# A change to a kernel

A Trainium2 kernel in raw Bass. Each change is traced through the code before it is run; then its result is given, and at the end why.

## The inputs

From the reference program:

~~~python
D_MODEL = 1024
BATCH = 1
SEQ = 512
DEPTH = 2
HEAD_DIM = 64
ROPE_THETA = 10000.0
EPS = 1e-6
NEG_INF = -1e30
Q_BLOCK = 128
MLA_HEADS = 8
MLA_Q_RANK = 256
MLA_KV_RANK = 128
MLA_NOPE_DIM = 64
MLA_ROPE_DIM = 32
MLA_V_DIM = 64
DIL_PATTERNS = ((128, 1), (512, 4), (2048, 16))
DIL_HEADS_PER_GROUP = 4
DIL_HEADS = DIL_HEADS_PER_GROUP * len(DIL_PATTERNS)
BAND_BLOCK = 128
NA_HEADS = 8
NA_KH = 8
NA_KW = 16
GRID_W = 64
N_BRANCH = 3
D_FF = -(-(8 * D_MODEL) // (3 * 256)) * 256
A_COLS = MLA_Q_RANK + MLA_KV_RANK + MLA_ROPE_DIM
B_COLS = 3 * DIL_HEADS * HEAD_DIM
C_COLS = 3 * NA_HEADS * HEAD_DIM
G_COLS = N_BRANCH * D_MODEL
IN_COLS = A_COLS + B_COLS + C_COLS + G_COLS
IN_SPLITS = (MLA_Q_RANK, MLA_Q_RANK + MLA_KV_RANK, A_COLS, A_COLS + B_COLS, A_COLS + B_COLS + C_COLS)
A_OUT = MLA_HEADS * MLA_V_DIM
B_OUT = DIL_HEADS_PER_GROUP * HEAD_DIM
C_OUT = NA_HEADS * HEAD_DIM
ATTN_W = D_MODEL // 2
N_Q_HEADS = ATTN_W // HEAD_DIM
N_KV_HEADS = N_Q_HEADS // 4
def setup_inputs(seed=0):
    out = dict(first_inputs(seed))
    for name, value in second_inputs(seed + 1).items():
        if name != "x":
            out[name + "_2"] = value
    return out
def setup_inputs(seed=0):
    import zlib
    import numpy as np
    out = dict(_drawn_inputs(seed))
    spreads = {}
    factors = {'g_mix': 8.0,
     'g_q': 8.0,
     'g_kv': 8.0,
     'rpb': 4.804,
     'g_ffn': 5.306,
     'g_final': 5.468,
     'b_ada_2': 8.0,
     'q_gain_2': 8.0,
     'k_gain_2': 8.0,
     'ln_b_2': 3.899}
    for name, (base, spread) in spreads.items():
        noise = np.random.default_rng([zlib.crc32(name.encode()), seed]).standard_normal(out[name].shape)
        drawn = base * np.exp(spread * noise) if base else spread * noise
        out[name] = __import__('jax').numpy.asarray(drawn.astype(out[name].dtype))
    for name, factor in factors.items():
        out[name] = (out[name] * factor).astype(out[name].dtype)
    return out
~~~

## The kernel

This version passes the check below. Parts that the changes do not touch are left out, as marked.

~~~python
from contextlib import ExitStack, contextmanager
import numpy as np
import concourse.bass as bass
from concourse import mybir
F32 = mybir.dt.float32
F32R = mybir.dt.float32r
ALU = mybir.AluOpType
ACT = mybir.ActivationFunctionType
AX_X = mybir.AxisListType.X
P = 128
T = 512
D = 1024
DC = D // P
# ... lines 14 to 53 left out
class Count:
    def __init__(self, start=0):
        self.base, self.k = start, 0
    def next(self, n=1):
        self.k += n
        return self.base + self.k
    def now(self):
        return self.base + self.k
# ... lines 62 to 64 left out
        before = [(c.base, c.k) for c, _ in counts]
# ... lines 66 to 72 left out
def build(nc, d):
    ctx = ExitStack()
    with ctx:
# ... lines 76 to 85 left out
        TILE = 4 * T
# ... lines 87 to 94 left out
        s32 = at("s32", [P, DC, T], scr)
# ... lines 96 to 103 left out
        cvu = at("cvu", [P, T], scr + 9 * TILE)
# ... lines 105 to 140 left out
        tmp = [pt_flat[:, i * T:(i + 1) * T] for i in range(3)]
        pt_3 = at("pt_3", [P, 768], scr + 3 * TILE)
        slots_b = [pt[:, 0, :], pt[:, 1, :], pt_3[:]]
        slots_a = [*tmp, at("pt_a", [P, T], y_at + 12 * TILE)[:]]
# ... lines 145 to 165 left out
        var = own("var", [P, 40])
        std = own("std", [P, 40])
        rs = own("rs", [P, 40])
        nt = own("nt", [P, 40])
        negmax = own("negmax", [P, 4])
        den = own("den", [P, 2, 8])
        rden = own("rden", [P, 8])
        one = own("one", [P, 1])
        inv = own("inv", [P, 2], F32R)
        inv_d, inv_p = inv[:, 0:1].bitcast(F32), inv[:, 1:2].bitcast(F32)
        dummy = own("dummy", [P, 16])
        rdens = own("rdens", [P, T])
        out_b, out_c = rdens[:, B_HEADS * HD:], flat[:, 4 * C_WIN:]
        ps = [ctx.enter_context(nc.psum_tensor(f"ps{b}", [P, T], F32)) for b in range(8)]
        def sem(name):
            return ctx.enter_context(nc.semaphore(name))
        landed = [sem(f"landed{s}") for s in range(2)]
        hi_made = sem("hi_made")
        half_split = [sem(f"half_split{s}") for s in range(2)]
        split = [sem(f"split{s}") for s in range(2)]
# ... lines 186 to 191 stand in the diff
        sq_ready = sem("sq_ready")
        sum_ready = sem("sum_ready")
        mean_done = sem("mean_done")
        pair_ready = sem("pair_ready")
        nsum_done = sem("nsum_done")
        var_ready = sem("var_ready")
        std_ready = sem("std_ready")
        rs_ready = sem("rs_ready")
        rsb_done = sem("rsb_done")
        hn_ready = sem("hn_ready")
        hhi_ready = sem("hhi_ready")
        h_ready = sem("h_ready")
        rsb_ready = sem("rsb_ready")
        gl_ready = sem("gl_ready")
        silu_ready = sem("silu_ready")
        ff_ready = sem("ff_ready")
        ln_ready = sem("ln_ready")
        post_done = sem("post_done")
        fin_done = sem("fin_done")
        c_ready = sem("c_ready")
# ... lines 212 to 287 left out
        def _(sp):
            split_n = [Count(), Count()]
            ud_n, ada_n = [Count(1), Count(1)], [Count(), Count()]
            ln_n, kv_n, rope_n = Count(), Count(), Count()
# ... lines 292 to 376 left out
                        load(s, d["w_out"][lay, 2 * j + (2 + s)])
                for s in range(2):
                    ud_n[s].next(4)
            for c in range(0, DC, 2):
                sp.wait_ge(ln_ready, ln_n.next(2))
                sp.dma_start(d["out"][:, c:c + 2], x[:, c:c + 2]).then_inc(out_done, 16)
            sp.wait_ge(out_done, 16 * (DC // 2))
        @block.gpsimd
        def _(pool):
            land_n, hi_n = [Count(), Count()], Count()
            done_n = [Count(), Count()]
            step_n, sq_n, ln_n, s_n = Count(), Count(), Count(), Count()
            def cut(s, cols=UNIT):
                pool.wait_ge(landed[s], land_n[s].next(16))
                n = done_n[s].next()
                for first, free, made in ((0, half_used[s], half_split[s]), (HALF, unit_done[s], split[s])):
                    r = slice(first, first + cols // 2)
                    pool.wait_ge(free, n)
                    pool.tensor_tensor(whi[:, s, r], raw[:, s, r], one[:, 0:1].to_broadcast([P, cols // 2]),
                                       ALU.mult).then_inc(hi_made, 1)
# ... lines 397 to 402 stand in the diff
                    if third == 2:
                        pool.wait_ge(s_done, s_n.now() + NQB * B_HEADS)
                    for c in range(first, end):
                        s = c % 2
                        factor = cvec[:, c:c + 1].to_broadcast([P, UNIT])
                        pool.wait_ge(landed[s], land_n[s].next(16))
                        if c == 0:
                            pool.tensor_tensor(acc, raw[:, s, :], factor, ALU.mult).then_inc(ada_used[s], 1)
                        else:
                            pool.tensor_tensor(raw[:, s, :], raw[:, s, :], factor, ALU.mult).then_inc(ada_step, 1)
                            pool.wait_ge(ada_step, step_n.next())
                            pool.tensor_tensor(acc, acc, raw[:, s, :], ALU.add).then_inc(ada_used[s], 1)
            def pair_sums(src, ready, count):
                for c in range(0, DC - 2, 2):
# ... lines 417 to 422 stand in the diff
                        cut(s, cols)
            pool.wait_ge(dve_step, 1)
            with repeat(pool, DEPTH, [(land_n[0], (UNITS_1[0] + 12) * 16), (land_n[1], (UNITS_1[1] + 12) * 16),
                                      (done_n[0], UNITS_1[0]), (done_n[1], UNITS_1[1]),
                                      (hi_n, 2 * sum(UNITS_1)), (step_n, 3 * (DC - 1)), (s_n, 80)]):
                pairs(B_TILES + 1)
                cut(0)
                cut(1, DC * HD)
                pairs(B_TILES // 2)
                cut(0)
                cut(1)
                pool.wait_ge(in_tab, 16 * N_TAB)
                ada(((0, 0, DC), (1, 0, EARLY_ADA)))
                cut(0)
                ada(((1, EARLY_ADA, DC), (2, 0, DC)))
                s_n.next(80)
                pairs(6)
                with repeat(pool, DC // 2, [(land_n[0], 80), (land_n[1], 80), (done_n[0], 5), (done_n[1], 5),
                                            (hi_n, 20)]):
                    for e in range(2):
                        for k in range(5):
                            cut((5 * e + k) % 2, UNIT if k < 4 else 2 * P)
                pairs(DC // 2)
                for part, n in enumerate(FF_PARTS):
                    pairs(n)
                    pairs(DC // 2, n * P)
            sq_n.next(SQ_1)
            for lay in range(DEPTH):
# ... lines 451 to 461 stand in the diff
            free_n = [Count(), Count()]
            ada_n = [Count(), Count()]
            sum_n, rs_n, h_n, pair_n, gl_n = Count(), Count(), Count(), Count(), Count()
            fin_n, c_n, cs_n, tr_n, nope_n = Count(), Count(), Count(), Count(), Count()
            p_n, pt_n, on_n, y_n, nm_n, mod_n = Count(), Count(), Count(), Count(), Count(), Count()
            pr_n, mg_n, kv_n, bs_n, kz_n, rb_n = Count(), Count(), Count(), Count(), Count(), Count()
            qn_n, qs_n, chu_n, dft_n, fou_n, y2_n, ex_n = Count(), Count(), Count(), Count(), Count(), Count(), Count()
            rd_n, odd_n, va_n = Count(), Count(), Count()
            def tiles(bank, s, n, moving, rest, m=P, half=None, each=None, halfway=None):
                out = ps[bank][0:m, :]
                per = n // 2 if half is None else n
                for c in range(n):
                    part, k = (c // per, c % per) if half is None else (half, c)
                    w = slice(part * HALF + k * m, part * HALF + (k + 1) * m)
                    if each:
                        pe.wait_ge(*each(c))
                    if halfway and c == per:
                        halfway()
                    if k == 0:
                        pe.wait_ge((half_split, split)[part][s], split_n[s].now())
# ... lines 482 to 529 left out
            def spread(vals, col, bank):
                for blk in range(NQB):
                    last = nc.tensor.matmul(ps[bank][:, blk * P:(blk + 1) * P],
                                            vals[:, col + blk:col + blk + 1].to_broadcast([P, P]), ident,
# ... lines 534 to 541 left out
            def attention(n_heads, scores, value, chunks, ring, slots, banks, o_banks, r_bank, o_read=None, between=None,
# ... lines 543 to 575 left out
                def reciprocals(qb):
# ... lines 577 to 579 left out
                    for hh in range(n_heads):
                        half = slice(HD * (hh % 2), HD * (hh % 2) + HD)
                        last = nc.tensor.matmul(ps[r_bank][half, hh // 2 * P:(hh // 2 + 1) * P],
                                                rden[:, hh:hh + 1].to_broadcast([P, HD]), ident, start=True, stop=True)
# ... lines 584 to 624 left out
            for _ in range(WARM):
                nc.tensor.matmul(ps[2][:], inv[:, 0:1].to_broadcast([P, P]), inv[:, 0:1].to_broadcast([P, T]),
                                 start=True, stop=True)
            with repeat(pe, DEPTH, [(split_n[0], UNITS_1[0]), (split_n[1], UNITS_1[1]), (free_n[0], 55), (free_n[1], 55),
# ... lines 629 to 646 left out
                def v_units(pairs_of_v, starts, banks, outputs=None, fill=lambda k: None, bank_read=lambda: None):
                    def turn_v(s):
# ... lines 649 to 651 left out
                        for c, k0 in enumerate(starts):
                            last = nc.tensor.transpose(ps[banks[c // 4]][:, c % 4 * P:(c % 4 + 1) * P],
                                                       tmp[s][:, k0:k0 + P], ident)
                        last.then_inc(post_done, 1)
                    free_v = [Count(), Count()]
# ... lines 657 to 833 left out
            sq_n = Count(SQ_1)
            def keep_clock(passes):
                for _ in range(passes):
                    nc.tensor.matmul(ps[2][:], inv[:, 0:1].to_broadcast([P, P]), y[:, 0, :], start=True, stop=True)
# ... lines 838 to 843 left out
            def mean_of(parts, bank, column=inv_d, between=()):
                for i, (part, sm, count) in enumerate(parts):
                    if i < len(between):
                        keep_clock(between[i])
                    pe.wait_ge(sm, count)
                    last = nc.tensor.matmul(ps[bank][:], column.to_broadcast([P, P]), part, start=(i == 0),
                                            stop=(i == len(parts) - 1))
                last.then_inc(mean_done, 1)
            def norm_of_squares(between):
                parts = chunk_sums(lnsq, sq_ready, sq_n)
                for i, (part, sm, count) in enumerate(parts):
                    if i < len(between):
                        keep_clock(between[i])
                    sums = token_sums([part], bank=4, waits=[(sm, count)], first=(i == 0), last=(i == len(parts) - 1))
                sums.then_inc(nsum_done, 1)
                keep_clock(6)
                pe.wait_ge(rs_ready, rs_n.next())
                spread(rs, 0, 7).then_inc(rsb_done, 1)
            ln_n = Count()
            for lay in range(DEPTH):
                h_hi, h_lo = h[:, 0:DC], h[:, DC:2 * DC]
                if lay == 0:
                    for c in range(DC):
                        if c == DC - 1:
                            keep_clock(8)
                        pe.wait_ge(h_ready, h_n.next())
                        nc.tensor.matmul(ps[5][:], inv[:, 0:1].to_broadcast([P, P]), h_hi[:, c, :], start=(c == 0), stop=False)
                        last = nc.tensor.matmul(ps[5][:], inv[:, 0:1].to_broadcast([P, P]), h_lo[:, c, :], start=False,
                                                stop=(c == DC - 1))
                    last.then_inc(mean_done, 1)
# ... lines 874 to 879 left out
                keep_clock(6)
# ... lines 881 to 903 left out
                def q_spread(t):
                    for blk in range(NQB):
                        for e in range(2):
                            col = 10 * blk + 2 * t + e
                            last = nc.tensor.matmul(ps[2 + t % 2][HD * e:HD * e + HD, blk * P:(blk + 1) * P],
                                                    rs[:, col:col + 1].to_broadcast([P, HD]), ident,
# ... lines 910 to 947 left out
                attention(8, g_scores, full_values(v2, lambda hh: (hh // 4) * HD), NQB, ring_3, tmp, (2, 3, 4), (7, 1), 5,
# ... lines 949 to 958 left out
                pe.wait_ge(in_fmix, ex_n.next(16))
                for t in range(2):
                    pe.wait_ge(fou_ready, fou_n.next())
                    nc.tensor.matmul(ps[2 + t][:], fmix[:, t, :], fou[:, t, :],
                                     start=True, stop=True).then_inc(mix_done, 1)
                y2_n.next(4)
                others = chunk_by_chunk(y2_done, y2_n, 4)
                y_hi, y_lo = y[:, 0:DC], y[:, DC:2 * DC]
                unit(0, DC, y_hi, y_lo, each=lambda c: (y_ready, y_n.now()) if c < 4 else others(c - 4))
                unit(1, DC, y_hi, y_lo)
                mean_of([(x[:, 0, :], bank_free[0], free_n[0].now() + 1)], 5, inv_p)
                pairs(DC // 2 - 1, DC, y_hi, y_lo)
                pe.wait_ge(sum_ready, sum_n.next())
                nc.tensor.matmul(ps[5][:], inv_d.to_broadcast([P, P]), tmp[2], start=True, stop=False)
                token_sums([tmp[2]], bank=4, last=False)
                pe.wait_ge(sum_ready, sum_n.next())
                token_sums([lnsq[:, 0]], bank=6, last=False)
                pe.wait_ge(bank_free[1], free_n[1].now() + 1)
                nc.tensor.matmul(ps[5][:], inv_d.to_broadcast([P, P]), x[:, DC - 1, :], start=False,
                                 stop=True).then_inc(mean_done, 1)
                token_sums([x[:, DC - 1, :]], bank=4, first=False)
                pe.wait_ge(sq_ready, sq_n.next(DC))
                token_sums([lnsq[:, DC - 1]], bank=6, first=False).then_inc(nsum_done, 1)
                keep_clock(7)
                pe.wait_ge(rs_ready, rs_n.next())
                spread(rs, 0, 7).then_inc(rsb_done, 1)
        @block.scalar
        def _(act):
            ud_n = [Count(1), Count(1)]
            free_n = [Count(1), Count(1)]
            var_n, hn_n, fin_n, post_n, gl_n, ff_n = Count(), Count(), Count(), Count(), Count(3), Count()
            proj_n, c_n = Count(), Count()
            nm_n, t_n, on_n, r_n = Count(), Count(), Count(), Count()
            m_n, kv_n = Count(), Count()
            tok_n, y2_n, mod_n = Count(), Count(), Count()
            def copy_out(s, dst, src, scale=1.0, func=ACT.Copy, m=P):
                act.wait_ge(unit_done[s], ud_n[s].next())
                nc.scalar.activation(dst, src, func, scale=scale).then_inc(bank_free[s], 1)
            def root(cols, first=0):
                act.wait_ge(var_ready, var_n.next())
                nc.scalar.activation(std[:, first:first + cols], var[:, first:first + cols], ACT.Sqrt).then_inc(std_ready, 1)
            def lead_of(c, gain):
                nc.scalar.activation(h[:, c, :], x[:, c, :], ACT.Copy, scale=gain[:, c:c + 1]).then_inc(hhi_ready, 1)
            def squared(c):
                nc.scalar.activation(s32[:, c, :], x[:, c, :], ACT.Square).then_inc(sq_ready, 1)
            def next_input(gain):
                for c in range(DC):
# ... lines 1006 to 1008 left out
            def attention(n_heads, cols, src, move_pt, y_out, ring, slots, r_bank, gated=False, between=None, group=2):
# ... lines 1010 to 1019 left out
                for i in range(n + 2):
# ... lines 1021 to 1025 left out
                    if i < n and (i % 2 == 1 if gated else move_pt):
                        act.wait_ge(t_done, t_0 + i + 1)
                        first = (6, 0)[i % 2] if chunks <= 4 else 6
                        if chunks > 4:
                            nc.scalar.activation(slots[i % len(slots)][:, 4 * P:cols], ps[0][:, 0:cols - 4 * P], ACT.Copy)
                        nc.scalar.activation(slots[i % len(slots)][:, 0:min(chunks, 4) * P], ps[first][:, 0:min(chunks, 4) * P],
                                             ACT.Copy).then_inc(odd_pt_ready if gated else pt_ready, 1)
                    if i + ahead < n:
                        expo(i + ahead)
                    if (i > 0 and i % n_heads == 0) if group == 2 else (i < n and i % n_heads == n_heads - 1):
                        r_n.next()
                        if not gated:
                            act.wait_ge(r_done, r_n.now())
                            nc.scalar.activation(rdens[:, 0:n_heads * HD], ps[r_bank][:, 0:n_heads * HD],
                                                 ACT.Copy).then_inc(r_got, 1)
                    if i > 1 and (i - 1) % n_heads == 0:
                        dst, srcy = y_out((i - 1) // n_heads - 1, 0)
                        act.wait_ge(on_ready, on_n.next())
                        nc.scalar.activation(dst, srcy, ACT.Copy).then_inc(yhi_ready, 1)
# ... lines 1045 to 1060 left out
            with repeat(act, DEPTH, [(ud_n[0], UNITS_1[0]), (ud_n[1], UNITS_1[1]), (free_n[0], 55), (free_n[1], 55), (var_n, 3),
                                     (post_n, 10), (fin_n, 22), (proj_n, 8), (c_n, 3), (kv_n, KV_STEPS - 1), (nm_n, 80),
                                     (t_n, 80), (on_n, 12), (r_n, 12), (gl_n, 3 * DC), (m_n, DC), (ff_n, FF_TILES)]):
                def rope_tiles(scale, times):
                    with repeat(act, times, [(ud_n[0], 1), (ud_n[1], 1), (fin_n, 2)]):
                        for s in range(2):
                            act.wait_ge(fin_done, fin_n.next())
                            act.wait_ge(unit_done[s], ud_n[s].next())
                            for half in range(4):
                                to, frm = 32 * half, 32 * (half ^ 1)
                                last = nc.scalar.activation(ps[4 + s][to:to + 32, :], ps[s][frm:frm + 32, :], ACT.Copy,
                                                            scale=scale)
                            last.then_inc(swapped[s], 1)
                def v_copies(times, parts):
                    with repeat(act, times, [(post_n, 2)]) as j:
                        for s in range(2):
                            act.wait_ge(post_done, post_n.next())
                            for bank, to in parts(bass.ds(P * (2 * j + s), P)):
                                n = to.shape[1]
                                last = nc.scalar.activation(to, ps[bank][:, 0:n * P].rearrange("p (c e) -> p c e", e=P), ACT.Copy)
# ... lines 1081 to 1084 left out
                def latent(u):
                    act.wait_ge(unit_done[u % 2], ud_n[u % 2].next())
                    nc.scalar.activation(c3[:, u, :], ps[u % 2][:], ACT.Copy)
# ... lines 1088 to 1091 left out
                def lead(src, to, halves):
                    for hh in range(B_HEADS):
                        r = slice(HD * (hh % 2), HD * (hh % 2) + HD)
                        for other in range(halves):
                            half = (hh + other) % 2
                            last = nc.scalar.activation(y[HD * half:HD * half + HD, to + hh, :], src[r, hh // 2, :], ACT.Copy)
# ... lines 1098 to 1111 left out
                def latents_and_v():
                    v_copies(3, lambda cols: [(7, vb_[:, :, cols])])
                    for u in range(3):
                        act.wait_ge(c_ready, c_n.next())
                        nc.scalar.activation(c3_hi[:, u, :], c3[:, u, :], ACT.Copy).then_inc(c3hi_ready, 1)
                attention(B_HEADS, 768, lambda i: ring_b[i % 3], True, y_block(Y_B, 2, b_order, [out_b]), ring_b, slots_b, 1,
                          between=latents_and_v)
                for i, bank in ((2, 3), (3, 4), (6, 7), (7, 1)):
                    act.wait_ge(proj_done, proj_n.now() + i + 1)
                    pair = i % 2 + i // 4 * 2
                    nc.scalar.activation(qa_[0:NOPE, 2 * pair, :], ps[bank][0:NOPE, :], ACT.Copy)
                    nc.scalar.activation(qa_[0:NOPE, 2 * pair + 1, :], ps[bank][NOPE:P, :], ACT.Copy).then_inc(nope_got, 1)
                proj_n.next(8)
                for pair in range(K_PAIRS):
                    bank = (0, 2, 3, 4)[pair]
                    act.wait_ge(kv_done, kv_n.next())
                    nc.scalar.activation(ka_[0:NOPE, 2 * pair, :], ps[bank][0:NOPE, :], ACT.Copy, scale=A_SCALE)
                    nc.scalar.activation(ka_[0:NOPE, 2 * pair + 1, :], ps[bank][NOPE:P, :], ACT.Copy,
# ... lines 1130 to 1133 left out
                nc.scalar.activation(va_[:, NQB - 1, :], ps[1][:], ACT.Copy).then_inc(kv_got, 1)
# ... lines 1135 to 1141 left out
                with repeat(act, DC // 2, [(ud_n[0], 5), (ud_n[1], 5), (gl_n, 6), (m_n, 2)]) as j:
                    for e in range(2):
# ... lines 1144 to 1149 left out
                        nc.scalar.activation(mg[:, bass.ds(2 * j + e, 1), :].rearrange("p a t -> p (a t)"), tmp[e],
                                             ACT.Copy).then_inc(mhi_ready, 1)
# ... lines 1152 to 1156 left out
                for part, n in enumerate(FF_PARTS):
                    with repeat(act, n, [(ud_n[0], 1), (ud_n[1], 1), (free_n[0], 1), (free_n[1], 1), (ff_n, 1)]) as j:
# ... lines 1159 to 1161 left out
                        nc.scalar.activation(prob[:, 0, 0:T], tmp[1], ACT.Silu).then_inc(silu_ready, 1)
                        free_n[1].next()
                        act.wait_ge(ff_ready, ff_n.next())
                        nc.scalar.activation(y[:, bass.ds(j, 1), :].rearrange("p a t -> p (a t)"), tmp[0],
                                             ACT.Copy).then_inc(mhi_ready, 1)
# ... lines 1167 to 1171 left out
            for lay in range(DEPTH):
                for k in range(DC):
                    act.wait_ge(hn_ready, hn_n.next())
                    c = FIRST_ORDER[k] if lay == 0 else k
                    nc.scalar.activation(lnsq[:, k, :], s32[:, c, :], ACT.Square).then_inc(sq_ready, 1)
# ... lines 1177 to 1180 left out
                for c in range(DC):
                    act.wait_ge(hn_ready, hn_n.next())
                    nc.scalar.activation(h[:, c, :], s32[:, c, :], ACT.Identity,
                                         bias=mod_all[:, lay, c:c + 1]).then_inc(hhi_ready, 1)
                for t, bank in enumerate((2, 3, 0, 1, 0)):
                    act.wait_ge(unit_done[t % 2], ud_n[t % 2].next())
                    nc.scalar.activation(qk2[:, t, :], ps[bank][:], ACT.Copy)
# ... lines 1188 to 1195 left out
                def lead(t):
                    act.wait_ge(fin_done, fin_n.next() + 2)
                    for g in range(2):
                        r = slice(HD * g, HD * g + HD)
                        if t < 4:
                            last = nc.scalar.activation(q_parts[2 * t + g][r, :], qk2[r, t, :], ACT.Copy)
                        else:
                            for half in range(2):
                                last = nc.scalar.activation(k_lead[g][HD * half:HD * half + HD, :], qk2[r, t, :], ACT.Copy)
# ... lines 1205 to 1210 left out
                def split_y2(t):
                    act.wait_ge(y2_ready, y2_n.next())
                    nc.scalar.activation(y[:, 4 + t, :], (cvy, ytmp, cvu, cvy)[t][:], ACT.Copy).then_inc(y2hi_ready, 1)
                for t in range(2):
                    split_y2(t)
                gate(7)
                def g_out(qb, rest):
                    return (y[:, 8 * rest:8 * rest + 4, qb * P:(qb + 1) * P],
                            out_g[:].rearrange("p (f q) -> p f q", q=P))
                attention(8, T, lambda i: ps[2 + i % 3][:], False, g_out, ring_3, tmp, 5, gated=True)
                for t in range(2):
                    act.wait_ge(tok_done, tok_n.next())
                    nc.scalar.activation(odd[:, t, :], ps[4 + t][:, 0:HALF_T], ACT.Copy).then_inc(odd_ready, 1)
                for t in range(2, 4):
                    split_y2(t)
                for s in range(2):
                    ud_n[s].next(DC // 2)
                    free_n[s].next(11)
                for m in range(DC):
                    act.wait_ge(bank_free[m % 2], free_n[m % 2].next())
# ... lines 1231 to 1236 stand in the diff
                    nc.scalar.activation(x[:, c, :], s32[:, c, :], ACT.Identity,
                                         bias=v2_all[:, lay, 32 + c:33 + c]).then_inc(ln_ready, 1)
        @block.vector
        def _(dve):
            st_n = Count(1)
            ud_n = [Count(1), Count(1)]
            free_n = [Count(1), Count(1)]
            nsum_n, std_n, rsb_n, hhi_n, rb_n = Count(), Count(), Count(), Count(), Count()
            post_n, proj_n, ch_n, fin_n = Count(10 * DEPTH), Count(), Count(), Count()
            s_n, t_n, o_n, p_n, r_n, yhi_n, bias_n = Count(), Count(), Count(), Count(), Count(), Count(), Count()
            adone_n, sq_n, pair_n, ln_n = Count(), Count(), Count(), Count()
            sig_n, mhi_n, mg_n, pr_n, ir_n, si_n = Count(), Count(), Count(), Count(3), Count(), Count()
            swap_n, turned_n = [Count(), Count()], Count()
            got_n, kv_n, chd_n = Count(), Count(), Count()
            qb_n, odd_n, mix_n, y2hi_n, qhi_n, bl_n = Count(), Count(), Count(), Count(), Count(), Count()
            def step(instruction):
                instruction.then_inc(dve_step, 1)
                dve.wait_ge(dve_step, st_n.next())
            def roots(cols, first=0, signal=True):
                r = slice(first, first + cols)
                dve.wait_ge(std_ready, std_n.next())
                step(nc.vector.reciprocal(rs[:, r], std[:, r]))
                step(nc.vector.tensor_tensor(nt[:, r], rs[:, r], rs[:, r], ALU.mult))
                step(nc.vector.scalar_tensor_tensor(out=nt[:, r], in0=nt[:, r], scalar=-0.5,
# ... lines 1261 to 1263 left out
                last.then_inc(rs_ready, 1) if signal else step(last)
# ... lines 1265 to 1276 left out
            def rest(c, gain):
                dve.wait_ge(hhi_ready, hhi_n.next())
                nc.vector.scalar_tensor_tensor(out=h[:, DC + c, :], in0=x[:, c, :], scalar=gain[:, c:c + 1],
                                               in1=h[:, c, :].bitcast(F32), op0=ALU.mult, op1=ALU.subtract).then_inc(h_ready, 1)
            def square(c):
                dve.wait_ge(sq_ready, sq_n.next())
                if c > 0:
                    to = sq_sum[:] if c == DC - 1 else s32[:, 0, :]
                    added = nc.vector.tensor_tensor(to, s32[:, 0, :], s32[:, c, :], ALU.add)
                    added.then_inc(sum_ready, 1) if c == DC - 1 else step(added)
# ... lines 1287 to 1294 left out
            def attention(n_heads, cols, maximum, move_pt, y_out, ring, slots, o_banks, out, r_bank, gated=False, between=None,
# ... lines 1296 to 1307 left out
                for i in range(n + 3):
# ... lines 1309 to 1329 left out
                    if block_end:
                        if gated:
                            dve.wait_ge(r_done, r_n.next())
                            step(nc.vector.tensor_tensor(rdens[:].rearrange("p (f q) -> p f q", q=P),
# ... lines 1334 to 1341 left out
                    if i > 2 and (i - 2) % n_heads == 0:
# ... lines 1343 to 1345 left out
                        nc.vector.tensor_tensor(lo_, src, hi_.bitcast(F32), ALU.subtract).then_inc(y_ready, 1)
            nc.vector.memset(one[:], 1.0).then_inc(dve_step, 1)
            nc.vector.memset(inv_d, 1.0 / D)
# ... lines 1349 to 1359 left out
            nc.vector.tensor_reduce(sq_sum[:], s32[:].rearrange("p c t -> p t c"), AX_X, ALU.add).then_inc(sum_ready, 1)
            with repeat(dve, DEPTH, [(st_n, STEPS_1), (ud_n[0], UNITS_1[0]), (ud_n[1], UNITS_1[1]), (free_n[0], 55), (free_n[1], 55),
# ... lines 1362 to 1364 left out
                step(nc.vector.tensor_copy(v1[:], v1_all[:, bass.ds(lay, 1), :].rearrange("p a v -> p (a v)")))
                step(nc.vector.tensor_copy(gnext[:], v1_all[:, bass.ds(lay + 1, 1), 0:DC].rearrange("p a v -> p (a v)")))
# ... lines 1367 to 1369 left out
                for i in range(2):
                    step(nc.vector.tensor_tensor(rope[:, i, :], rope[:, i, :], rsb[:], ALU.mult))
                nc.vector.memset(dummy[:, 13:14], 0.0)
                def b_rope(dst, first, times, scale=1.0):
                    with repeat(dve, times, [(free_n[0], 1), (free_n[1], 1), (swap_n[0], 1), (swap_n[1], 1),
                                             (turned_n, 2)]) as j:
                        for s in range(2):
                            dve.wait_ge(swapped[s], swap_n[s].next())
                            nc.vector.scalar_tensor_tensor(out=tmp[s], in0=ps[s][:], scalar=scale, in1=rope[:, 0, :],
# ... lines 1379 to 1383 left out
                            nc.vector.tensor_tensor(to, ps[4 + s][:].rearrange("p (i f) -> p i f", f=4),
                                                    tmp[s].rearrange("p (i f) -> p i f", f=4),
                                                    ALU.add).then_inc(fin_done, 1)
                def b_rest(src, lead, to):
                    dve.wait_ge(blead_ready, bl_n.next())
                    for hh in range(B_HEADS):
                        r = slice(HD * (hh % 2), HD * (hh % 2) + HD)
                        place, half = to(hh)
                        last = nc.vector.tensor_tensor(y[HD * half:HD * half + HD, place, :], src[r, hh // 2, :],
                                                       y[r, lead + hh, :].bitcast(F32), ALU.subtract)
# ... lines 1394 to 1415 left out
                def for_both(tile):
                    return tile[:, 0:NQB].unsqueeze(1).to_broadcast([P, 2, NQB])
# ... lines 1418 to 1420 left out
                step(nc.vector.tensor_tensor(rs2[:], rs[:, 0:NQB], rs[:, 0:NQB], ALU.mult))
                step(nc.vector.tensor_tensor(two(var, AT_C), two(var, AT_C), for_both(rs2), ALU.mult))
# ... lines 1423 to 1427 left out
                step(nc.vector.tensor_tensor(krt[64:96, :], krt[64:96, :], prob_3[64:96, 0:T], ALU.add))
# ... lines 1429 to 1438 left out
                def v_scaled(times, order):
                    with repeat(dve, times, [(ud_n[0], 1), (ud_n[1], 1), (fin_n, 2)]):
                        for s in range(2):
                            dve.wait_ge(fin_done, fin_n.next())
                            dve.wait_ge(unit_done[s], ud_n[s].next())
                            to, frm = order(tmp[s], ps[s][:])
                            _, by = order(tmp[s], rsb[:])
                            nc.vector.tensor_tensor(to, frm, by, ALU.mult).then_inc(bank_free[s], 1)
                def latents_split():
                    for u in range(3):
                        dve.wait_ge(c3hi_ready, ch_n.next())
                        last = nc.vector.tensor_tensor(c3_lo[:, u, :], c3[:, u, :], c3_hi[:, u, :].bitcast(F32), ALU.subtract)
                    last.then_inc(c3_split, 1)
                def b_max(ph, hh, i):
# ... lines 1453 to 1455 left out
                    step(nc.vector.tensor_tensor(masked[:, T:768], ps[3 + 2 * (i % 2)][:, 0:2 * P],
# ... lines 1457 to 1467 left out
                nc.vector.tensor_copy(ka_[64:96, :, :], krt[64:96, :].unsqueeze(1).to_broadcast([32, A_HEADS, T]))
                for four, banks in enumerate(((0, 2), (5, 6))):
                    dve.wait_ge(proj_done, proj_n.now() + 4 * four + 2)
                    straight, turned = ps[banks[0]], tmp[four]
                    nc.vector.tensor_tensor(turned, ps[banks[1]][:], tab_a[:, 1, :], ALU.mult)
                    step(nc.vector.tensor_tensor(straight[:], straight[:], tab_a[:, 0, :], ALU.mult))
# ... lines 1474 to 1510 left out
                def c_max(b, hh, i):
                    step(nc.vector.tensor_tensor(ring_c[i % 4], ps[2 + i % 4][:, 0:C_WIN], bias_c[:, C_BIAS[b], hh, :], ALU.add))
# ... lines 1513 to 1523 left out
                with repeat(dve, DC // 2, [(ud_n[0], 5), (ud_n[1], 5), (sig_n, 6), (pr_n, 6), (mhi_n, 2), (st_n, 2)]) as j:
                    for e in range(2):
# ... lines 1526 to 1528 left out
                        t1, t2 = tmp[e], tmp[2]
# ... lines 1530 to 1536 left out
                        step(nc.vector.tensor_tensor(t1, t1, t2, ALU.add))
# ... lines 1538 to 1542 left out
                        nc.vector.tensor_tensor(mg[:, bass.ds(2 * j + (DC + e), 1), :].rearrange("p a t -> p (a t)"), t1,
                                                mg[:, bass.ds(2 * j + e, 1), :].rearrange("p a t -> p (a t)").bitcast(F32),
                                                ALU.subtract).then_inc(mg_ready, 1)
# ... lines 1546 to 1562 left out
                def feed_forward(j, banks):
                    dve.wait_ge(unit_done[0], ud_n[0].next())
                    nc.vector.tensor_tensor(tmp[1], ps[banks[0]][:], rsb[:], ALU.mult).then_inc(bank_free[0], 1)
                    dve.wait_ge(unit_done[1], ud_n[1].next())
                    nc.vector.tensor_tensor(tmp[2], ps[banks[1]][:], rsb[:], ALU.mult).then_inc(bank_free[1], 1)
                    free_n[0].next()
                    dve.wait_ge(mg_ready, mg_n.now())
                    mg_n.next()
                    dve.wait_ge(silu_ready, si_n.next())
                    dve.wait_ge(bank_free[1], free_n[1].next())
                    nc.vector.tensor_tensor(tmp[0], tmp[2], prob[:, 0, 0:T], ALU.mult).then_inc(ff_ready, 1)
                    dve.wait_ge(mhi_ready, mhi_n.next())
                    nc.vector.tensor_tensor(y[:, bass.ds(j + 8, 1), :].rearrange("p a t -> p (a t)"), tmp[0],
                                            y[:, bass.ds(j, 1), :].rearrange("p a t -> p (a t)").bitcast(F32),
                                            ALU.subtract).then_inc(mg_ready, 1)
                for part, n in enumerate(FF_PARTS):
                    peeled = 1 if part == 0 else 0
                    if peeled:
                        feed_forward(0, (2, 3))
                    with repeat(dve, n - peeled, [(ud_n[0], 1), (ud_n[1], 1), (free_n[0], 1), (free_n[1], 1), (si_n, 1),
                                                  (mhi_n, 1), (mg_n, 1)]) as j:
                        feed_forward(j + peeled, (0, 1))
                    if part < 2:
                        residual()
                    else:
# ... lines 1588 to 1594 stand in the diff
                def input_chunk(c):
                    if lay == 0:
                        return nc.vector.scalar_tensor_tensor(out=s32[:, c, :], in0=x[:, c, :], scalar=gfin[:, c:c + 1],
                                                              in1=ps[5][:], op0=ALU.mult, op1=ALU.subtract)
                    return nc.vector.tensor_tensor(s32[:, c, :], x[:, c, :], ps[3][:], ALU.subtract)
                dve.wait_ge(mean_done, mean_n.next())
                for k in range(DC):
                    if lay == 0 and k == 3:
                        dve.wait_ge(nsum_done, nsum_n.next())
                        nc.vector.tensor_scalar(var[:, second], ps[6][:, first], 1.0 / D, EPS, ALU.mult,
                                                ALU.add).then_inc(var_ready, 1)
                    if lay == 0 and k == 5:
                        roots(NQB, NQB, signal=False)
                        step(nc.vector.tensor_tensor(rs2[:], rs[:, second], rs[:, second], ALU.mult))
                    input_chunk(FIRST_ORDER[k] if lay == 0 else k).then_inc(hn_ready, 1)
                dve.wait_ge(nsum_done, nsum_n.next())
                if lay == 0:
                    step(nc.vector.scalar_tensor_tensor(out=var[:, first], in0=ps[4][:, first], scalar=1.0 / D,
                                                        in1=rs2[:], op0=ALU.mult, op1=ALU.mult))
                    nc.vector.tensor_scalar(var[:, first], var[:, first], LN_EPS, None, ALU.add).then_inc(var_ready, 1)
# ... lines 1615 to 1621 left out
                for c in range(DC + 2):
                    if c < DC:
                        nc.vector.scalar_tensor_tensor(out=s32[:, c, :], in0=s32[:, c, :], scalar=mod[:, DC + c:DC + c + 1],
                                                       in1=ps[7][:], op0=ALU.mult, op1=ALU.mult).then_inc(hn_ready, 1)
                    if c >= 2:
                        dve.wait_ge(hhi_ready, hhi_n.next())
                        nc.vector.scalar_tensor_tensor(out=h[:, DC + c - 2, :], in0=s32[:, c - 2, :],
                                                       scalar=mod[:, c - 2:c - 1], in1=h[:, c - 2, :].bitcast(F32),
                                                       op0=ALU.add, op1=ALU.subtract).then_inc(h_ready, 1)
# ... lines 1631 to 1636 left out
                step(nc.vector.tensor_scalar(qg8[:], vec[:, 40:41], HD_SCALE, None, ALU.mult))
# ... lines 1638 to 1643 left out
                def q_rest(t):
                    dve.wait_ge(qhi_ready, qhi_n.next())
                    for g in range(2):
# ... lines 1647 to 1652 left out
                        last = nc.vector.tensor_tensor(lo_, qk2[r, t, :], hi_.bitcast(F32), ALU.subtract)
                    last.then_inc(q_split, 1)
                conv_out = (cvy[:], ytmp[:])
                def convolution(t):
                    w = [vec[:, 42 + 3 * t + j:43 + 3 * t + j] for j in range(3)]
                    out = conv_out[t]
                    step(nc.vector.tensor_tensor(cvu[:], aux[:, 4 + t, :], aux[:, 2 + t, :], ALU.mult))
                    step(nc.vector.tensor_scalar(out, cvu[:], w[1], None, ALU.mult))
                    step(nc.vector.scalar_tensor_tensor(out=out[:, 1:T], in0=cvu[:, 0:T - 1], scalar=w[0],
                                                        in1=out[:, 1:T], op0=ALU.mult, op1=ALU.add))
                    step(nc.vector.scalar_tensor_tensor(out=out[:, 0:T - 1], in0=cvu[:, 1:T], scalar=w[2],
                                                        in1=out[:, 0:T - 1], op0=ALU.mult, op1=ALU.add))
                    step(nc.vector.tensor_tensor(out, out, aux[:, 6 + t, :], ALU.mult))
                for t in range(6):
# ... lines 1667 to 1676 left out
                    if t >= 1:
                        dve.wait_ge(post_done, post_n.next())
                        tile = qk2[:, t - 1, :]
                        nc.vector.tensor_tensor(tmp[t % 2], ps[4 + (t - 1) % 2][:], rope[:, 1, :], ALU.mult)
                        step(nc.vector.tensor_tensor(tile, tile, rope[:, 0, :], ALU.mult))
                        nc.vector.tensor_tensor(tile, tile, tmp[t % 2], ALU.add).then_inc(fin_done, 1)
# ... lines 1683 to 1685 left out
                def put_y(t, src):
                    dve.wait_ge(y2hi_ready, y2hi_n.next())
                    nc.vector.tensor_tensor(y[:, 12 + t, :], src, y[:, 4 + t, :].bitcast(F32),
                                            ALU.subtract).then_inc(y2_done, 1)
# ... lines 1690 to 1706 left out
                attention(8, T, lambda qb, hh, i: ps[2 + i % 3][:], True, g_out, ring_3, tmp, (7, 1), [out_g[:]], 5, gated=True,
                          between=channel_parts, aside=conv_rest)
                for t in range(2):
# ... lines 1710 to 1712 left out
                    nc.vector.tensor_tensor(fou[:, t, mid + 1:T], ps[2 + t][:, mid - 1:0:-1], odd[:, t, mid - 1:0:-1],
                                            ALU.subtract).then_inc(fou_ready, 1)
                for t in range(2):
                    dve.wait_ge(mix_done, mix_n.next())
                    four = (cvu, cvy)[t][:]
# ... lines 1718 to 1723 left out
                for m in range(DC):
                    if m == 0:
                        step(nc.vector.tensor_scalar(tmp[0], x[:, 0, :], ALPHA, None, ALU.mult))
                    else:
                        if m == 1:
                            dve.wait_ge(mean_done, mean_n.next())
                        step(nc.vector.scalar_tensor_tensor(out=tmp[m % 2], in0=x[:, m, :], scalar=ALPHA, in1=ps[5][:],
                                                            op0=ALU.mult, op1=ALU.subtract))
                    if m >= 2:
                        added = nc.vector.tensor_tensor(tmp[2], x[:, 0, :] if m == 2 else tmp[2], x[:, m - 1, :], ALU.add)
                        added.then_inc(sum_ready, 1) if m == DC - 1 else step(added)
                        dve.wait_ge(sq_ready, sq_0 + m)
                        added = nc.vector.tensor_tensor(lnsq[:, 0, :], lnsq[:, 0, :], lnsq[:, m - 1, :], ALU.add)
                        added.then_inc(sum_ready, 1) if m == DC - 1 else step(added)
                    dve.wait_ge(unit_done[m % 2], ud_n[m % 2].next())
                    resid = nc.vector.scalar_tensor_tensor(out=x[:, m, :], in0=ps[m % 2][:], scalar=mod[:, 16 + m:17 + m],
                                                           in1=tmp[m % 2], op0=ALU.mult, op1=ALU.add)
                    resid.then_inc(bank_free[m % 2], 1)
                    if m == 1:
                        step(nc.vector.tensor_tensor(x[:, 0, :], x[:, 0, :], ps[5][:], ALU.subtract))
                        nc.vector.memset(dummy[:, 13:14], 0.0).then_inc(hn_ready, 1)
                def centre(c):
                    return nc.vector.tensor_tensor(s32[:, c, :], x[:, c, :], ps[5][:], ALU.subtract)
                dve.wait_ge(mean_done, mean_n.next())
                centre(0)
                dve.wait_ge(nsum_done, nsum_n.next())
                nc.vector.tensor_scalar(nt[:, second], ps[4][:, first], 1.0 / D, None, ALU.mult)
                step(nc.vector.tensor_scalar(var[:, first], ps[6][:, first], 1.0 / D, LN_EPS, ALU.mult, ALU.add))
                step(nc.vector.tensor_tensor(nt[:, second], nt[:, second], nt[:, second], ALU.mult))
                nc.vector.tensor_tensor(var[:, first], var[:, first], nt[:, second], ALU.subtract).then_inc(var_ready, 1)
                centre(1)
# ... lines 1755 to 1764 stand in the diff
    f = np.float32
    pos = np.arange(T, dtype=f)
    def angles(dim):
        inv = np.power(f(THETA), -np.arange(0, dim, 2, dtype=f) / f(dim)).astype(f)
        a = (pos[:, None] * inv[None, :]).astype(f)
        return np.cos(a).T.astype(f), np.sin(a).T.astype(f)
    c, s = angles(HD)
    rope_b = np.stack([np.tile(np.concatenate([c, c]), (2, 1)), np.tile(np.concatenate([-s, s]), (2, 1))], 1)
    c, s = angles(ROPE)
    cc, ss = np.concatenate([c, c]), np.concatenate([-s, s])
    tab_a = np.stack([np.tile(cc, (4, 1)), np.tile(ss, (4, 1))], 1)
    half = HD // 2
    inv = (f(1.0) / np.power(f(THETA), np.arange(0, half, 2, dtype=f) / f(half))).astype(f)
    parts = []
    for p in (np.repeat(np.arange(ROWS), GRID), np.tile(np.arange(GRID), ROWS)):
        a = (p.astype(f)[:, None] * inv).astype(f)
        parts.append((np.cos(a).T.astype(f), np.sin(a).T.astype(f)))
    rope_2 = np.stack([np.tile(np.concatenate([c for c, _ in parts for _ in range(2)]), (2, 1)),
                       np.tile(np.concatenate([q for _, s in parts for q in (-s, s)]), (2, 1))], 1)
# ... lines 1784 to 1882 left out
~~~

## The check

Each version is built for the chip and then run in the instruction-level simulator with its race detector on. The run must end, and the outputs must be finite and agree with the reference within bounds. A version can fail by a data race, a semaphore race, a deadlock, NaN or inf, wrong values, a read of memory that it has not written, or a refusal by the build. The simulator fills memory that was never written with NaN and refuses most reads of bytes that still belong to an earlier tile. The race detector takes semaphore waits and drains, with what follows from them, as order. Queue order serves between TensorE's matmuls and transposes, except in the row-tile case below; on another engine it does not order a compute instruction's write after an earlier compute instruction's read, whatever the distance. It also counts as data races, when nothing orders them, two engines on one PSUM bank and 32-partition quadrant, reads included; two matmuls from different row tiles of one tiling mode into one bank and quadrant; and two Pool instructions in which different Q7 cores both read or both write the same 16 partitions, the cores being counted from each operand's start partition. A wait on an engine's compute instruction covers its earlier compute instructions. Most reads of SBUF or PSUM bytes last written under another tensor's name are refused, padding included.

## Change 1, to the kernel above

~~~diff
--- before.py
+++ after.py
@@ -186,6 +186,8 @@
         half_used = [sem(f"half_used{s}") for s in range(2)]
         unit_done = [sem(f"unit_done{s}") for s in range(2)]
         bank_free = [sem(f"bank_free{b}") for b in range(2)]
+        mean_kept, far_centred = sem("mean_kept"), sem("far_centred")
+        NEAR = 5
         ada_step = sem("ada_step")
         ada_used = [sem(f"ada_used{s}") for s in range(2)]
         ada_done = sem("ada_done")
@@ -397,6 +399,7 @@
                     pool.wait_ge(hi_made, hi_n.next())
                     pool.tensor_tensor(wlo[:, s, r], raw[:, s, r], whi[:, s, r].bitcast(F32),
                                        ALU.subtract).then_inc(made, 1)
+            mk_n = Count()
             def ada(parts):
                 for third, first, end in parts:
                     acc = ada_acc[:, third, :]
@@ -417,6 +420,10 @@
                     pool.wait_ge(ready, count.next(2))
                     pool.tensor_tensor(lnsq[:, c], src[:, c], src[:, c + 1], ALU.add).then_inc(pair_ready, 1)
                 count.next(2)
+            def centre_far():
+                pool.wait_ge(mean_kept, mk_n.next())
+                for c in range(NEAR, DC):
+                    pool.tensor_tensor(s32[:, c, :], x[:, c, :], cvu[:], ALU.subtract).then_inc(far_centred, 1)
             def pairs(n, cols=UNIT):
                 with repeat(pool, n, [(land_n[0], 16), (land_n[1], 16), (done_n[0], 1), (done_n[1], 1), (hi_n, 4)]):
                     for s in range(2):
@@ -451,11 +458,13 @@
                 cut(0)
                 cut(1)
                 if lay > 0:
+                    centre_far()
                     pair_sums(x, ln_ready, ln_n)
                 pair_sums(lnsq, sq_ready, sq_n)
                 pairs(IN2_UNITS // 2 - 1)
                 pairs(DC // 2)
                 sq_n.next(DC)
+            centre_far()
         @block.tensor
         def _(pe):
             split_n = [Count(1), Count(1)]
@@ -1231,6 +1240,8 @@
                     if m == 0:
                         act.wait_ge(hn_ready, hn_n.next())
                     nc.scalar.activation(lnsq[:, m, :], x[:, m, :], ACT.Square).then_inc(sq_ready, 1)
+                act.wait_ge(mean_done, 3 * lay + 3)
+                nc.scalar.activation(cvu[:], ps[5][:], ACT.Copy).then_inc(mean_kept, 1)
                 root(NQB)
                 for c in range(DC):
                     act.wait_ge(hn_ready, hn_n.next())
@@ -1588,7 +1599,7 @@
                         residual_and_input(gnext[:])
             scales = mod_all[:, :, DC:3 * DC]
             nc.vector.tensor_scalar(scales, scales, 1.0, None, ALU.add).then_inc(mod_ready, 1)
-            mean_n = Count()
+            mean_n, far_n = Count(), Count()
             for lay in range(DEPTH):
                 vec, mod = v2_all[:, lay, :], mod_all[:, lay, :]
                 first, second = slice(0, NQB), slice(NQB, 2 * NQB)
@@ -1755,10 +1766,11 @@
                 roots(NQB)
                 for c in range(2, 4):
                     centre(c)
+                step(centre(NEAR - 1))
                 dve.wait_ge(rsb_done, rsb_n.next())
                 for c in range(DC):
-                    if c + 4 < DC:
-                        step(centre(c + 4))
+                    if c >= NEAR:
+                        dve.wait_ge(far_centred, far_n.next())
                     nc.vector.scalar_tensor_tensor(out=s32[:, c, :], in0=s32[:, c, :], scalar=vec[:, 24 + c:25 + c],
                                                    in1=ps[7][:], op0=ALU.mult, op1=ALU.mult).then_inc(hn_ready, 1)
 def tables():
~~~

### Trace

1. Hunks in order.
 - Declarations: semaphores `mean_kept` and `far_centred`, constant `NEAR = 5`.
 - Pool: counter `mk_n`.
 - Pool: `centre_far()` waits on `mean_kept`, reads `x[:, 5..7]` and `cvu`, writes `s32[:, 5..7]` and increments `far_centred` three times.
 - Pool layer loop: a `centre_far()` before `pair_sums(x, ln_ready, ln_n)` when `lay > 0`, and one after the loop.
 - ACT: a wait on `mean_done` at `3 * lay + 3`, then a copy of `ps[5]` into `cvu` that increments `mean_kept`.
 - DVE: counter `far_n`.
 - DVE tail: chunk 4 is centred with a `step` before the `rsb_done` wait. Chunks 5 to 7 are no longer centred there, and `far_centred` is awaited instead.

2. Is the constant `3 * lay + 3` the right count of `mean_done`? In layer 0 the PE increments it with `last.then_inc(mean_done, 1)` after the input means (1). The call `mean_of([(x[:, 0, :], ...)], 5, inv_p)` gives 2, and the matmul on `x[:, DC - 1, :]` with `stop=True` gives 3. DVE consumes the same three in layer 0: before the `input_chunk` loop, at `m == 1`, and before `centre(0)`. In layer 1 the PE input part is partly left out, but DVE's `mean_n` takes three more, so its final wait there is at 6. ACT waits at 3 and at 6, which matches DVE's final wait. `mean_n` starts at 0 in this part, so no earlier increments are implied.

3. How many increments do the new semaphores get, and in what order are they awaited? `mean_kept` goes to 1 in layer 0 and 2 in layer 1. Pool's `mk_n.next()` asks for 1 at the start of its lay 1 pass and 2 after the loop. `far_centred` reaches 3, then 6. DVE waits at 1, 2, 3 for c = 5, 6, 7 of layer 0, and 4, 5, 6 for layer 1. Each semaphore has one incrementing engine, so no foreign increment can meet a wait.

4. Can Pool block in front of `centre_far()`? On its lay 1 pass it first runs `cut(0)` and `cut(1)`, which wait on `landed`, `half_used` and `unit_done` of units from layer 0's end. The PE's last units of layer 0 precede its final mean and do not need `far_centred`. DVE waits for `far_centred` only after `rsb_done`. The PE reaches that through `rs_ready`, which comes from ACT's `root(NQB)` and DVE's `roots(NQB)`; neither needs Pool's centred chunks. After that, `pair_sums(x, ln_ready, ln_n)` comes later on Pool, so the chain ACT copy, Pool, DVE, ACT `ln_ready`, Pool has no cycle. Some lines at the PE's loop head are left out, but nothing printed closes a deadlock.

5. Are the near chunks complete before they are scaled in place? Chunks 0, 1, 2 and 3 are issued, then `step(centre(NEAR - 1))` handles chunk 4 and waits on `dve_step`. A wait on an engine's compute instruction covers its earlier compute instructions, so all five are covered. For c = 5, `dve.wait_ge(far_centred, 1)` covers Pool's first subtraction; for c = 7 the count is 3. DVE's in-place write then follows Pool's write. No chunk is left uncentred.

6. Who owns the `cvu` bytes? `s32` spans 8 tiles from `scr`; `cvu` sits at `scr + 9 * TILE`, so the copy does not hit `s32`. The earlier uses of `cvu` are the convolution, DVE's product into `four` at `t = 0`, `split_y2(2)` on ACT and `put_y` on DVE. The final `mean_done` comes after the PE's waits on `y2_done`, which DVE gives after `y2hi_ready`, so these uses are ordered before ACT's write. Pool reads `cvu` under the same name after `mean_kept`. Layer 1's convolution writes it after DVE has awaited `far_centred` at 3. The Pool operands are SBUF fp32, legal for that engine, which cannot access PSUM; hence the copy.

7. Who reads `ps[5]`, and what orders the new reader? Before the change DVE alone read this mean. Now ACT runs:
`act.wait_ge(mean_done, 3 * lay + 3)`
`nc.scalar.activation(cvu[:], ps[5][:], ACT.Copy)`
DVE runs:
`dve.wait_ge(mean_done, mean_n.next())`
`centre(0)`
and `centre` is a subtraction with `ps[5][:]` as its second operand. For layer 0 both waits are at 3. Both engines then read bank 5 on partitions 0 to 127, so all four quadrants are shared.

8. Could some other wait separate them? ACT's previous instruction is the Square of chunk 7, released by `bank_free[1]`, and the PE needs that same DVE result before raising `mean_done` to 3. So ACT can stand at the `mean_done` wait together with DVE. Between its wait and `centre(0)` DVE waits for nothing from ACT's copy. ACT's copy waits for nothing that `centre(0)` increments, and `centre(0)` increments nothing at all. The first later link from ACT is `std_ready`, awaited in `roots(NQB)`, after both `centre(0)` and `centre(1)`. Thus both of those reads are unordered with the copy. For `centre(2)` onward, `std_ready` orders the copy earlier.

9. Does read against read matter? The Trainium skill's PSUM page states that two engines on one bank and quadrant at once collide, ScalarE reading against VectorE reading included, with wrong data for the readers. The check counts it as a data race. Different columns would not help, and here the whole bank is read by both.

10. Other places, briefly. The next layer's writes to bank 5 come after DVE's waits on `far_centred`, hence after ACT's copy. `x[:, 5..7]` is overwritten by ACT's final activation only after `hn_ready`, which follows Pool's reads through `far_centred`. Pool's write of `s32` comes after the `mean_done` chain, so the printed readers of those bytes are done.

11. Weighing: counts, liveness, `cvu` and the in-place scaling all hold. The fault is that ACT's copy of `ps[5]` and DVE's `centre(0)` are released by the same increment with no order between them. It occurs in layer 0 first, on any schedule under an order-based detector. The forecast is a PSUM bank conflict reported as a data race.

Verdict before the run: it fails with a data race (chance of passing: 4 in 100).

### Result

The version failed with a data race.

~~~text
PsumBankConflict: PSUM bank conflict (core 0): Activation READ(ps5) and the earlier DVE READ(ps5) both use PSUM bank 5, partitions 0-31, and nothing orders them: the earlier instruction is DVE instruction #1363 and engine Activation is only synchronized with DVE instructions through #1362.
Prior Instruction I-12423 : DVE TensorTensor wait:S[mean_done]>=3 out=[dt.float32@s32_55_set:[[4096, 128], [1, 512]]] in=[dt.float32@x_49_set:[[4096, 128], [1, 512]], dt.float32@ps5_set:[[512, 128], [1, 512]]] op=AluOpType.subtract 
Current Instruction I-9871 : ACT Activation wait:S[mean_done]>=3 out=[dt.float32@cvu_64_set:[[512, 128], [1, 512]]] in=[dt.float32@ps5_set:[[512, 128], [1, 512]], 0, 1, 0] func=ActivationFunctionType.Copy  update:S[mean_kept]++1
~~~

## Trying a fix

Steps 7 and 8 of the trace found this fault. DVE instruction #1363 (I-12423) is `centre(0)`, while ACT's copy I-9871 is ordered only through #1362; both wait for `mean_done` at 3, in layer 0. `centre(1)` is equally exposed, so DVE has to wait for the copy before either.

~~~diff
--- before.py
+++ after.py
@@ -1757,4 +1757,5 @@
                     return nc.vector.tensor_tensor(s32[:, c, :], x[:, c, :], ps[5][:], ALU.subtract)
                 dve.wait_ge(mean_done, mean_n.next())
+                dve.wait_ge(mean_kept, lay + 1)
                 centre(0)
                 dve.wait_ge(nsum_done, nsum_n.next())
~~~

`mean_kept` reaches 1 and then 2, one per layer, so `lay + 1` puts all of DVE's centring after ACT's copy. DVE's earlier `ps[5]` reads precede the third `mean_done` through `bank_free`. The copy needs nothing from DVE beyond that point, so no cycle arises. Pool's wait on the same semaphore consumes nothing, and the next increment follows both waits. The remaining risk is a hidden conflict on `cvu` or `s32` bytes in left-out lines. Chance of passing: 87 in 100.

The patched version passed the check.

The run bears out the cause and the patch, which cures the fault: all of DVE's centring reads of bank 5 now follow ACT's copy, in both layers. It gives up the overlap of `centre(0)` with the copy, and holds DVE's variance work back too, since that stands behind the new wait in queue order. Pool's share of the centring is kept. The patched version was not run on a chip.

## Why change 1 failed

The deciding rule stands in the message and in the Trainium skill's PSUM page: two engines on one bank and quadrant need an order, reads included.

Before the change DVE alone read this mean, so its own queue kept its reads of bank 5 apart, and `mean_done` only had to order them behind the PE. Moving the copy behind `root(NQB)` would not be enough alone: `var_ready` covers `centre(0)` but not `centre(1)`.

A chip is exposed too: that page measured ScalarE reads against VectorE reads raising `PSUM_COLLISION` and returning wrong data. Here one increment starts both. This kernel's overlap on a chip is not run.

The trace in hindsight. Steps 7 and 8 decided it, and step 9 supplied the read-against-read rule. The recount gives `mean_done` at 3 and 6, `far_centred` at 3 and 6, and `mean_kept` at 1 and 2, as traced.

Step 2's layer 1 increments, step 4's start of the Pool loop and step 10's next writes to bank 5 rested partly on left-out lines. The patched version keeps the `centre_far()` handoff, the `NEAR` split, ACT's wait at `3 * lay + 3` and its copy of `ps[5]` into `cvu`. Its passing run therefore closes these doubts under the check.

To carry over. When a change gives a second engine a read of a PSUM bank, look for an order, direct or through other engines, between it and every access, read or write, that another engine makes to that bank in the same 32-partition quadrants. Two waits on the same producer's increment order neither reader against the other.
